# A change to a kernel

A Trainium2 kernel in raw Bass for eight cores. Each change is traced through the code before it is run; then its result is given, and at the end why.

## The inputs

From the reference program:

~~~python
D_MODEL = 1024
BATCH = 4
SEQ = 4096
DEPTH = 1
CHUNK = 64
HEAD_DIM = 64
FOX_HEADS = 8
FOX_WIDTH = FOX_HEADS * HEAD_DIM
SGU_GROUPS = 8
SGU_GROUP_DIM = 64
SGU_WIDTH = SGU_GROUPS * SGU_GROUP_DIM
SGU_LEN = 128
Q_BLOCK = 128
N_BRANCH = 2
D_FF = 4 * D_MODEL
IN_COLS = 3 * FOX_WIDTH + FOX_HEADS + 2 * SGU_WIDTH + N_BRANCH * D_MODEL
EPS = 1e-6
kernel_name = "hybrid_fox_gmlp_gated_block"
def setup_inputs(seed: int = 0) -> dict:
    key = jax.random.key(seed)
    ks = jax.random.split(key, 16)
    f32 = jnp.float32
    nrm = lambda k, shape, fan_in: jax.random.normal(k, shape, f32) * (fan_in ** -0.5)
    return {
        "x": jax.random.normal(ks[0], (BATCH, SEQ, D_MODEL), f32),
        "norm1_g": 1.0 + 0.02 * jax.random.normal(ks[1], (DEPTH, D_MODEL), f32),
        "w_in": nrm(ks[2], (DEPTH, D_MODEL, IN_COLS), D_MODEL),
        "b_f": jax.random.uniform(ks[3], (DEPTH, FOX_HEADS), f32, 1.0, 3.0),
        "ln_v_g": 1.0 + 0.02 * jax.random.normal(ks[4], (DEPTH, SGU_WIDTH), f32),
        "ln_v_b": 0.02 * jax.random.normal(ks[5], (DEPTH, SGU_WIDTH), f32),
        "w_sgu": nrm(ks[6], (DEPTH, SGU_GROUPS, SGU_LEN, SGU_LEN), SGU_LEN),
        "b_sgu": 1.0 + 0.1 * jax.random.normal(ks[7], (DEPTH, SGU_GROUPS, SGU_LEN), f32),
        "w_a": nrm(ks[8], (DEPTH, FOX_WIDTH, D_MODEL), FOX_WIDTH),
        "w_b": nrm(ks[9], (DEPTH, SGU_WIDTH, D_MODEL), SGU_WIDTH),
        "w_o": nrm(ks[10], (DEPTH, D_MODEL, D_MODEL), D_MODEL),
        "norm2_g": 1.0 + 0.02 * jax.random.normal(ks[11], (DEPTH, D_MODEL), f32),
        "w_up": nrm(ks[12], (DEPTH, D_MODEL, D_FF), D_MODEL),
        "w_down": nrm(ks[13], (DEPTH, D_FF, D_MODEL), D_FF),
        "normf_g": 1.0 + 0.02 * jax.random.normal(ks[14], (D_MODEL,), f32),
    }
~~~

## The kernel

This version passes the check below. Parts that the changes do not touch are left out, as marked.

~~~python
import contextlib
from collections import deque
import numpy as np
import concourse.bass as bass
import concourse.mybir as mybir
from concourse.bass_utils import run_bass_kernel_spmd
F32 = mybir.dt.float32
BF16 = mybir.dt.bfloat16
AF = mybir.ActivationFunctionType
ALU = mybir.AluOpType
D = 1024
T = 2048
NH = 8
# ... lines 14 to 37 left out
class Sched:
# ... lines 39 to 82 left out
    def emit(self, stack):
# ... lines 84 to 86 left out
        for e in self.ENGS:
            c = 0
            for o in self.ops[e]:
                if o.dma:
                    b = o.sem
                    if id(b) not in bufsems:
                        bufsems[id(b)] = stack.enter_context(nc.semaphore("d_" + b.name))
# ... lines 94 to 123 left out
KB = 1024
OFF_P = 0
OFF_T = 9 * KB
OFF_W = 19 * KB
OFF_HO = 43 * KB
OFF_VP = 75 * KB
# ... lines 130 to 132 left out
OFF_PT = 147 * KB + 512
# ... lines 134 to 138 left out
OFF_AS = 205 * KB + 512
OFF_MG = OFF_KP
# ... lines 141 to 145 left out
def build():
    nc = bass.Bass("TRN2", target_bir_lowering=False)
    dt_in = lambda n, s: nc.dram_tensor(n, s, F32, kind="ExternalInput").ap()
# ... lines 149 to 152 left out
    wmrg_d = dt_in("wmrg", [8, 128, 24 * 128])
# ... lines 154 to 165 left out
    qind_d = dt_in("qind", [NIND, T])
    out_d = nc.dram_tensor("out", [4, 128, 8 * 512], F32, kind="ExternalOutput").ap()
    scrt_d = nc.dram_tensor("scrt", [4, 128, 4096], BF16, kind="Internal").ap()
    scrk_d = nc.dram_tensor("scrk", [NH * NAUG, 4096], BF16, kind="Internal").ap()
    scrq_d = nc.dram_tensor("scrq", [NH * NAUG, T], BF16, kind="Internal").ap()
    st = contextlib.ExitStack()
    with st:
# ... lines 173 to 177 left out
        def reg(name, segs, parts=(0, 128)):
            assert name not in Bn, name
            b = Buf(name)
            for n2, (segs2, parts2) in ext.items():
                if parts[0] < parts2[1] and parts2[0] < parts[1]:
                    if any(o1 < o2 + l2 and o2 < o1 + l1 for o1, l1 in segs for o2, l2 in segs2):
                        b.alias.append(Bn[n2])
                        Bn[n2].alias.append(b)
# ... lines 186 to 188 left out
        def B(name):
            return Bn[name]
        def at(name, cols, dt, off, bufs=True, parts=(0, 128)):
            nb = cols * (4 if dt == F32 else 2)
            assert off + nb <= ARENA, name
            t = nc.alloc_sbuf_tensor_at(name, [128, cols], dt, offset=base + off)
            if bufs:
                reg(name, [(off, nb)], parts)
            return t
        pcur = [OFF_P]
        def palloc(name, cols, dt):
# ... lines 200 to 202 left out
            assert pcur[0] <= OFF_T
# ... lines 204 to 211 left out
        lng = palloc("lng", 512, F32)
        wsTb = palloc("wsTb", 8 * 128, BF16)
# ... lines 214 to 223 left out
        rstd = [at("rstd%d" % i, 512, F32, OFF_T + 2 * KB * i) for i in range(2)]
        yst = [at("yst%d" % i, 512, BF16, OFF_T + (4 + i) * KB) for i in range(2)]
        spt_all = at("spt_all", 256, F32, OFF_T + 6 * KB, False)
        for i in range(8):
            reg("spt%d" % i, [(OFF_T + 6 * KB + 128 * i, 128)])
        sm = OFF_T + 7 * KB
# ... lines 230 to 241 left out
        WV, WK, WQ = [at(n, 4096, BF16, OFF_W + 8 * KB * i) for i, n in enumerate(("WV", "WK", "WQ"))]
        hown = at("hown", 8 * T, BF16, OFF_HO, False)
        hprev = at("hprev", 8 * 512, BF16, OFF_HP, False)
        for kc in range(8):
            for I in range(4):
                reg("ho%d_%d" % (kc, I), [(OFF_HO + (kc * T + I * 512) * 2, 1024)])
            reg("hp%d" % kc, [(OFF_HP + kc * 1024, 1024)])
        VP = at("VP", 32 * 516, BF16, OFF_VP, False)
        reg("VPo", [(OFF_VP, 32 * 516 * 2)])
        for b_ in range(32):
            reg("VP%d" % b_, [(OFF_VP + b_ * 1032, 1032)])
        QT = at("QT", 4 * T, BF16, OFF_QT, False)
        for p in range(4):
            for I in range(4):
                reg("QT%d_%d" % (p, I), [(OFF_QT + (p * T + I * 512) * 2, 1024)])
                reg("ya%d_%d" % (p, I), [(OFF_QT + (p * T + I * 512) * 2, 1024)])
        yaT = QT
        KpT = [at("KpT%d" % i, 4096, BF16, OFF_KP + 8 * KB * i, False) for i in range(2)]
        QpT = [at("QpT%d" % i, T, BF16, OFF_QP + 4 * KB * i, False) for i in range(2)]
# ... lines 261 to 265 left out
        PT = [at("PT%d" % i, 1024, BF16, OFF_PT + 2 * KB * i) for i in range(3)]
        xbuf = [at("xbuf%d" % i, 8 * 512, F32, OFF_X0 + 16 * KB * i, False) for i in range(2)]
        for i in range(2):
            for hf in range(4):
                reg("xb%d%d" % (i, hf), [(OFF_X0 + 16 * KB * i + 4 * KB * hf, 4 * KB)])
        sq = at("sq", 8 * 512, BF16, OFF_SQ, False)
        for kc in range(8):
            reg("sq%d" % kc, [(OFF_SQ + KB * kc, KB)])
        kst = [at("kst%d" % i, 512, BF16, OFF_KS + KB * i) for i in range(4)]
        astg = [at("astg%d" % i, 512, BF16, OFF_AS + KB * i) for i in range(2)]
        WU, WSV = [at(n, 4096, BF16, OFF_W + 8 * KB * i) for i, n in enumerate(("WU", "WSV"))]
        lg = [at("lg%d" % i, 512, F32, OFF_X0 + 2 * KB * i if i < 20 else OFF_W + (16 + 2 * (i - 20)) * KB) for i in range(24)]
        Wg = [at("Wg%d" % i, 16 * 128, BF16, OFF_HP + 4 * KB * i) for i in range(2)]
        g32 = [at("g32%d" % i, 512, F32, OFF_VP + (16 + 2 * i) * KB) for i in range(4)]
        vln = [at("vln%d" % i, 512, BF16, OFF_VP + (24 + i) * KB) for i in range(4)]
        stmp = [at("stmp%d" % i, 512, F32, OFF_VP + (28 + 2 * i) * KB) for i in range(2)]
        uT = at("uT", 4 * T, BF16, OFF_VP, False)
        for I in range(4):
# ... lines 284 to 289 stand in the diff
        mergedT = at("mergedT", 8 * T, BF16, OFF_MG, False)
        for dc in range(8):
            for I in range(4):
                reg("mg%d_%d" % (dc, I), [(OFF_MG + (dc * T + I * 512) * 2, 1024)])
        sig = [[at("sig%d%d" % (i, j), 512, F32, OFF_VP + (16 + 4 * i + 2 * j) * KB) for j in range(2)] for i in range(2)]
        m1 = [[at("m1%d%d" % (i, j), 512, F32, OFF_VP + (24 + 4 * i + 2 * j) * KB) for j in range(2)] for i in range(2)]
        xres = [at("xres%d" % i, 512, F32, OFF_XR + 2 * KB * i if i < 3 else OFF_T + 2 * KB * (i - 2)) for i in range(7)]
        x1T = at("x1T", 8 * T, F32, OFF_HO, False)
        for dc in range(8):
            for I in range(4):
                reg("x1_%d_%d" % (dc, I), [(OFF_HO + (dc * T + I * 512) * 4, 2048)])
        h2T = at("h2T", 8 * T, BF16, OFF_H2, False)
        for kc in range(8):
            for I in range(4):
                reg("h2_%d_%d" % (kc, I), [(OFF_H2 + (kc * T + I * 512) * 2, 1024)])
        sq2 = at("sq2", 8 * 512, BF16, OFF_QT, False)
        for kc in range(8):
            reg("sq2_%d" % kc, [(OFF_QT + kc * 1024, 1024)])
        fup = [at("fup0", 4096, BF16, OFF_QT + 8 * KB), at("fup1", 4096, BF16, OFF_W)]
# ... lines 309 to 311 left out
        for i in range(2):
            for fc in range(4):
                reg("aT%d_%d" % (i, fc), [(OFF_MG + 4 * KB * i + fc * 1024, 1024)])
                reg("rl%d_%d" % (i, fc), [(OFF_MG + 8 * KB + 8 * KB * i + fc * 2048, 2048)])
        rs2 = at("rs2", 512, F32, OFF_T)
        ostg = [at("ostg%d" % i, 512, F32, OFF_T + 2 * KB * (i + 1)) for i in range(4)]
        pss = nc.alloc_psum_tensor("pss", [128, 8 * 512], F32)
        def ps(b, n=1):
            return pss[:, b * 512:(b + n) * 512]
        PB = []
# ... lines 322 to 324 left out
        for n_ in ["scrk%d" % i for i in range(8)] + ["scrq%d" % i for i in range(4)] + ["scrt%d_%d" % (p, i) for p in range(4) for i in range(8)]:
            Bn[n_] = Buf(n_)
        def mm(out, lhsT, rhs, start, stop, r, w):
            S.op("pe", lambda e, a=(out, lhsT, rhs, start, stop): e.matmul(a[0], a[1], a[2], start=a[3], stop=a[4]), r, w)
        def act(out, in_, func, r, w, scale=1.0, bias=None):
            if bias is None:
                S.op("act", lambda e, a=(out, in_, func, scale): e.activation(out=a[0], in_=a[1], func=a[2], scale=a[3]), r, w)
            else:
                S.op("act", lambda e, a=(out, in_, func, scale, bias): e.activation(out=a[0], in_=a[1], func=a[2], scale=a[3], bias=a[4]), r, w)
        def acopy(out, in_, r, w):
            S.op("act", lambda e, a=(out, in_): e.copy(a[0], a[1]), r, w)
        def tt(eng, out, in0, in1, op, r, w):
            S.op(eng, lambda e, a=(out, in0, in1, op): e.tensor_tensor(a[0], a[1], a[2], a[3]), r, w)
# ... lines 338 to 344 left out
        def memset(eng, ap, v, w, r=()):
            S.op(eng, lambda e, a=(ap, v): e.memset(a[0], a[1]), r, w)
        def ld(eng, out, in_, wbuf, r=()):
            S.dma(eng, lambda e, a=(out, in_): e.dma_start(out=a[0], in_=a[1]), r, [wbuf], wbuf)
        order = []
        for I in range(4):
            order += [(1, I), (0, I)]
        def xload(pos, eng="pool"):
            own, I = order[pos]
            src = xown_d if own else xprev_d
            i_ = pos % 2
            for hf in range(4):
                bf = B("xb%d%d" % (i_, hf))
                S.dma(eng, lambda e, a=(xbuf[i_][:, hf * 1024:(hf + 1) * 1024], src[I, :, hf * 1024:(hf + 1) * 1024]): e.dma_start(out=a[0], in_=a[1]),
                      [], [bf], bf if eng == "pool" else Buf("xs%d" % hf))
        memset("dve", epsT[:], EPS, [B("epsT")])
        ld("act", gains[:], gains_d[:, :], B("gains"))
        ld("act", bfb[:], bf_d[0:1, :].broadcast_to([128, 32]), B("bfb"))
        xload(0, "sp")
        ld("pool", onesb[:], cst_d[:, 256:384], B("onesb"))
        ld("pool", wf[:], wf_d[:, :], B("wf"))
        ld("pool", WV[:], wproj_d[0], B("WV"), [B("xb03")])
        xload(1)
        ld("pool", WK[:], wproj_d[1], B("WK"))
        ld("pool", WQ[:], wproj_d[2], B("WQ"))
        ld("sp", bexp[0:32, :], bexp_d[:, 0:32], B("bexp"))
        ld("sp", trif[:], cst_d[:, 128:256], B("trif"), [B("xb13")])
        ld("sp", onesf[:], cst_d[:, 256:384], B("onesf"))
        ld("pool", identb[:], cst_d[:, 0:128], B("identb"))
        ld("pool", trimaskb[:], cst_d[:, 384:512], B("trimaskb"))
        for kb in range(2):
            ld("pool", KpT[kb][64 + NAUG:KROWS, :], kind_d[:, :], B("Ki%d" % kb))
            ld("pool", QpT[kb][64 + NAUG:KROWS, :], qind_d[:, :], B("Qi%d" % kb))
        VP4 = VP[:, :].rearrange("p (b q c) -> p b q c", q=4, c=129)
        memset("dve", VP4[:, :, :, 64], 1.0, [B("VPo")])
# ... lines 380 to 386 left out
        def hsl(pos, kc, c0, n):
            own, I = order[pos]
            if own:
                return hown[:, kc * T + I * 512 + c0:kc * T + I * 512 + c0 + n]
            return hprev[:, kc * 512 + c0:kc * 512 + c0 + n]
        def hbuf(pos, kc):
            own, I = order[pos]
            return B("ho%d_%d" % (kc, I)) if own else B("hp%d" % kc)
# ... lines 395 to 402 left out
        def later(n, fn):
            late.append([n, fn])
# ... lines 405 to 407 left out
        def sq_q(pos):
            i_ = pos % 2
            def mk(kc):
                return (0.0, lambda: act(sq[:, kc * 512:(kc + 1) * 512], xbuf[i_][:, kc * 512:(kc + 1) * 512], AF.Square,
                                         [B("xb%d%d" % (i_, kc // 2))], [B("sq%d" % kc)]))
            return [mk(kc) for kc in range(8)]
        rdone, fdone = set(), set()
        def rms_q(pos):
            i_ = pos % 2
            c = {}
            def q(j):
                if j == 0:
                    c["b"] = fbank()
                pb = c["b"]
                for kc in range(4 * j, 4 * j + 4):
                    mm(ps(pb), onesb[:], sq[:, kc * 512:(kc + 1) * 512], kc == 0, kc == 7, [B("sq%d" % kc), B("onesb")], [PB[pb]])
                if j == 1:
                    def fin():
                        act(rstd[i_][:], ps(pb), AF.Ln, [PB[pb], B("epsT")], [B("rstd%d" % i_)], scale=1.0 / 1024.0, bias=epsT[:, 0:1])
                        act(rstd[i_][:], rstd[i_][:], AF.Exp, [B("rstd%d" % i_)], [B("rstd%d" % i_)], scale=-0.5)
                        rdone.add(pos)
                    later(1, fin)
            return [(4 * PASS, lambda: q(0)), (4 * PASS, lambda: q(1))]
        def stt_q(pos):
            i_ = pos % 2
            def mk(kc):
                return (0.0, lambda: stt_1(pos, kc))
            return [mk(kc) for kc in range(8)]
# ... lines 436 to 451 left out
        def v_q(pos, blk):
            own, I = order[pos]
            gb = (4 * own + I) * 4 + blk
            def mms(pv, kc):
                mm(ps(pv), hsl(pos, kc, blk * 128, 128), WV[:, kc * 512:(kc + 1) * 512], kc == 0, kc == 7, [hbuf(pos, kc), B("WV")], [PB[pv]])
            def evict(pv):
                pv4 = ps(pv).rearrange("p (q e d) -> p q e d", e=2, d=64)
                cp("dve", VP4[:, gb, :, 0:64], pv4[:, :, 0, :], [PB[pv]], [B("VP%d" % gb)])
                cp("dve", VP4[:, gb, :, 65:129], pv4[:, :, 1, :], [PB[pv]], [B("VP%d" % gb)])
            return unit_q(mms, evict)
        def f_q(pos):
            own, I = order[pos]
            ci = 4 * own + I
            def q():
                pb = fbank()
                for blk in range(4):
                    for kc in range(8):
                        mm(pss[:, pb * 512 + blk * 8:pb * 512 + blk * 8 + 8], hsl(pos, kc, blk * 128, 128), wf[:, kc * 8:(kc + 1) * 8],
                           kc == 0, kc == 7, [hbuf(pos, kc), B("wf")], [PB[pb]])
                tt("dve", zt[:], pss[:, pb * 512:pb * 512 + 32], bfb[:], ALU.add, [PB[pb], B("bfb")], [B("zt")])
                def fin():
                    act(et[:], zt[:], AF.Exp, [B("zt")], [B("et")], scale=-1.0)
                    act(spt_all[:, ci * 32:(ci + 1) * 32], et[:], AF.Ln, [B("et")], [B("spt%d" % ci)], bias=1.0)
                    fdone.add(pos)
                later(2, fin)
            return [(0.85, q)]
        ksn = [0]
        def kq_q(pos, p, isq):
            own, I = order[pos]
            ci = 4 * own + I
            wt, wn = (WQ, "WQ") if isq else (WK, "WK")
            def mms(pb, kc):
                mm(ps(pb), wt[:, kc * 512 + p * 128:kc * 512 + (p + 1) * 128], hsl(pos, kc, 0, 512), kc == 0, kc == 7, [hbuf(pos, kc), B(wn)], [PB[pb]])
            def evict(pb):
                if isq:
                    cp("dve", QT[:, p * T + I * 512:p * T + (I + 1) * 512], ps(pb), [PB[pb]], [B("QT%d_%d" % (p, I))])
                else:
                    ki = ksn[0] % 4
                    ksn[0] += 1
                    cp("dve", kst[ki][:], ps(pb), [PB[pb]], [B("kst%d" % ki)])
                    S.dma("sp", lambda e, a=(scrt_d[p, :, ci * 512:(ci + 1) * 512], kst[ki][:]): e.dma_start(out=a[0], in_=a[1]),
                          [B("kst%d" % ki)], [B("scrt%d_%d" % (p, ci))], B("kst%d" % ki))
            return unit_q(mms, evict)
# ... lines 495 to 499 left out
        def fin_tot(c):
            def q():
# ... lines 502 to 504 left out
                for h in range(8):
                    mm(pss[0:32, pb * 512 + h:pb * 512 + h + 1], sp3[:, :, h], onesf[:, 0:1], True, True, SPA + [B("onesf")], [PB[pb]])
                cp("dve", totT[0:32, :], pss[0:32, pb * 512:pb * 512 + 8], [PB[pb]], [B("totT")])
                t_b = totT[0:32, :].unsqueeze(1).broadcast_to([32, 4, 8])
                for o in range(2):
                    b0 = 16 * o + 4 * c
                    tt("dve", xfin[0:32, o * 32:(o + 1) * 32].rearrange("p (b h) -> p b h", h=8),
                       bexp[0:32, b0:b0 + 4].unsqueeze(2).broadcast_to([32, 4, 8]), t_b, ALU.mult, [B("bexp"), B("totT")], [B("xfin")])
            return [(0.5, q)]
        def fin_cum(c):
            def q():
                pb = fbank()
                o = pss[:, pb * 512:pb * 512 + 64]
                mm(o, trif[:], spo[:, :, c * 32:(c + 1) * 32], True, False, [B("trif"), B("spt%d" % c), B("spt%d" % (4 + c))], [PB[pb]])
                mm(o, onesf[0:32, :], xfin[0:32, :], False, True, [B("onesf"), B("xfin")], [PB[pb]])
                cp("dve", hia[:], o, [PB[pb]], [B("hia")])
                tt("dve", r1a[:], o, hia[:], ALU.subtract, [PB[pb], B("hia")], [B("r1a")])
                cp("dve", loa[:], r1a[:], [B("r1a")], [B("loa")])
                tt("dve", r2a[:], r1a[:], loa[:], ALU.subtract, [B("r1a"), B("loa")], [B("r2a")])
                cp("dve", lo2a[:], r2a[:], [B("r2a")], [B("lo2a")])
                for j, (tb, tn) in enumerate(((hia, "hia"), (loa, "loa"), (lo2a, "lo2a"))):
                    v = tb[:, :].rearrange("p (b h) -> p b h", h=8)
                    cp("dve", AK4[:, :, :, 3 + j], v, [B(tn)], [B("AK")])
                    ts("dve", AQ4[:, :, :, j], v[:, 4:8, :], -8.0, None, ALU.mult, ALU.bypass, [B(tn)], [B("AQ")])
            return [(0.5, q)]
        ac = [0]
        def fin_tr(c, kind):
            def q():
# ... lines 533 to 536 left out
                for b4 in range(4):
                    mm(pss[0:48, pb * 512 + b4 * 128:pb * 512 + (b4 + 1) * 128], src[:, (b0 + b4) * 48:(b0 + b4 + 1) * 48], identb[:], True, True,
# ... lines 539 to 547 left out
        def headload(n):
            I, h = divmod(n, NH)
            kb, p, r0 = n % 2, h // 2, 64 * (h % 2)
            w = 512 * (I + 1)
            o2 = lambda ap: ap.rearrange("p (o t) -> p o t", o=2)[:, :, 0:w]
            cs = [o * 4 + i for o in range(2) for i in range(I + 1)]
            qs = slice(I * 512, (I + 1) * 512)
            ld("sp", o2(KpT[kb][0:64, :]), o2(scrt_d[p, r0:r0 + 64, :]), B("Kd%d" % kb), [B("scrt%d_%d" % (p, ci)) for ci in cs])
            ld("sp", QpT[kb][0:64, qs], QT[r0:r0 + 64, p * T + I * 512:p * T + (I + 1) * 512], B("Qd%d" % kb), [B("QT%d_%d" % (p, I))])
            ld("sp", o2(KpT[kb][64:64 + NAUG, :]), o2(scrk_d[h * NAUG:(h + 1) * NAUG, :]), B("Ka%d" % kb), [B("scrk%d" % ci) for ci in cs])
            ld("sp", QpT[kb][64:64 + NAUG, qs], scrq_d[h * NAUG:(h + 1) * NAUG, qs], B("Qa%d" % kb), [B("scrq%d" % I)])
        def lg_q(dc, I, j):
            li = (dc * 4 + I) * 2 + j
            wg = Wg[dc % 2]
            def mms(pb, kc):
                mm(ps(pb), wg[:, j * 1024 + kc * 128:j * 1024 + (kc + 1) * 128], hown[:, kc * T + I * 512:kc * T + (I + 1) * 512], kc == 0, kc == 7,
                   [B("Wg%d" % (dc % 2)), B("ho%d_%d" % (kc, I))], [PB[pb]])
            def evict(pb):
                cp("dve", lg[li][:], ps(pb), [PB[pb]], [B("lg%d" % li)])
            return unit_q(mms, evict)
        def gload(dc):
            ld("pool", Wg[dc % 2][:], wmrg_d[dc][:, 1024:3072], B("Wg%d" % (dc % 2)))
        def sv_q(b):
            I, q_ = divmod(b, 4)
            def mms(pb, kc):
                mm(ps(pb), hown[:, kc * T + b * 128:kc * T + (b + 1) * 128], WSV[:, kc * 512:(kc + 1) * 512], kc == 0, kc == 7,
                   [B("ho%d_%d" % (kc, I)), B("WSV")], [PB[pb]])
            def evict(pb):
                gt, gB = g32[b % 4], B("g32%d" % (b % 4))
                s6, s6B, b4 = st6[b % 2], B("st6%d" % (b % 2)), b % 4
                act(gt[:], ps(pb), AF.Gelu, [PB[pb]], [gB])
                S.op("dve", lambda e, a=(s6[:, 0:6], gt[:]): e.bn_stats(a[0], a[1]), [gB], [s6B])
                S.op("dve", lambda e, a=(mv[b4][:, 0:2], s6[:, 0:6]): e.bn_aggr(a[0], a[1]), [s6B], [B("mv%d" % b4)])
                ts("dve", tv[b4][:], mv[b4][:, 1:2], EPS, None, ALU.add, ALU.bypass, [B("mv%d" % b4)], [B("tv%d" % b4)])
# ... lines 582 to 590 stand in the diff
            I, cc = divmod(n, 4)
            def mms(pb, kc):
                mm(ps(pb), WU[:, kc * 512 + cc * 128:kc * 512 + (cc + 1) * 128], hown[:, kc * T + I * 512:kc * T + (I + 1) * 512],
                   kc == 0, kc == 7, [B("WU"), B("ho%d_%d" % (kc, I))], [PB[pb]])
            def evict(pb):
                act(uT[:, cc * T + I * 512:cc * T + (I + 1) * 512], ps(pb), AF.Gelu, [PB[pb]], [B("uT%d_%d" % (I, q_)) for q_ in range(4)])
            return unit_q(mms, evict)
        def mix_q(b):
            def q():
                while b not in vdone:
                    late.popleft()[1]()
                pb = fbank()
                vl, vB = vln[b % 4], B("vln%d" % (b % 4))
                i2 = b % 2
                for g in range(8):
                    pr, gp = g // 2, g % 2
                    mm(pss[gp * 64:(gp + 1) * 64, pb * 512 + pr * 128:pb * 512 + (pr + 1) * 128], vl[:, g * 64:(g + 1) * 64],
                       wsTb[:, g * 128:(g + 1) * 128], True, True, [vB, B("wsTb")], [PB[pb]])
                tt("dve", stmp[i2][:], ps(pb), bsT[:], ALU.add, [PB[pb], B("bsT")], [B("stmp%d" % i2)])
                uv = uT[:, :].rearrange("p (c t) -> p c t", t=T)[:, :, b * 128:(b + 1) * 128]
                uB = B("uT%d_%d" % (b // 4, b % 4))
                tt("dve", uv, stmp[i2][:, :].rearrange("p (c t) -> p c t", t=128), uv, ALU.mult, [B("stmp%d" % i2), uB], [uB])
            return [(0.6, q)]
        def bias2():
            pb = fbank()
            for g in range(8):
                pr, gp = g // 2, g % 2
                mm(pss[gp * 64:(gp + 1) * 64, pb * 512 + pr * 128:pb * 512 + (pr + 1) * 128], onesb[:, 0:64], wsTb[:, g * 128:(g + 1) * 128], True, True,
                   [B("onesb"), B("wsTb")], [PB[pb]])
            for pr in range(4):
# ... lines 621 to 627 stand in the diff
                out.append(q)
                out += pieces[:per]
                pieces = pieces[per:]
            return out + pieces
        def step_fill(it):
            if it[0] > 0.0 and late:
                for l_ in late:
                    l_[0] -= 1
                rest = []
                while late:
                    l_ = late.popleft()
                    if l_[0] <= 0:
                        l_[1]()
                    else:
                        rest.append(l_)
                late.extend(rest)
            it[1]()
            return it[0]
        def run(qs):
            for it in qs:
                step_fill(it)
        def ev(fn):
# ... lines 650 to 656 stand in the diff
        run(sq_q(0) + rms_q(0))
        flush_late()
        run(stt_q(0))
        xload(2)
        run(v_q(0, 0) + v_q(0, 1) + sq_q(1) + v_q(0, 2) + v_q(0, 3) + f_q(0))
        run(rms_q(1))
        flush_late()
        run(stt_q(1))
        xload(3)
        run(v_q(1, 0) + f_q(1) + v_q(1, 1) + v_q(1, 2) + fin_tot(0) + v_q(1, 3))
# ... lines 667 to 705 stand in the diff
                qs += weave(t1, sq_q(o + 2), 2)
                qs += rms_q(o + 2)
                qs += weave(t2, stt_q(o + 2), 2)
# ... lines 709 to 715 stand in the diff
                    qs += ev(lambda: xload(e + 4))
            else:
                qs += t1 + t2 + [("pair", (c, 2))]
# ... lines 719 to 725 stand in the diff
                for I in range(4):
                    for j in range(2):
                        qs += lg_q(dc, I, j)
# ... lines 729 to 734 stand in the diff
        for c in range(1, 4):
            fill.extend(chunk_list(c))
            if c == 1:
                fill.extend(ev(small_loads))
            fill.append(("win", c))
        fill.extend(lg_list())
        fill.append(("win", 4))
        done = set()
        def pop_fill():
            it = fill.popleft()
            if isinstance(it[0], str):
                done.add(it)
                return 0.0
            return step_fill(it)
        def ensure(marker):
            while marker not in done:
                pop_fill()
        def slab(blk, h):
            b0 = blk * 516 + (h // 2) * 129 + 64 * (h % 2)
            return VP[:, b0:b0 + 65]
        steps = []
        for n in range(4 * NH):
            I = n // NH
# ... lines 758 to 763 left out
            for gi, g in enumerate(gl):
                steps.append((n, g, gi, gi == len(gl) - 1, 2 if gi < len(gl) - 1 else 1))
        G = len(steps)
        def emit_S(k):
            n, g, gi, last, nb = steps[k]
            I = n // NH
            if gi == 0:
                if n % NH == 0 and I > 0:
                    ensure(("ready", I))
            kb = n % 2
            for j, q0, bi, co, dg in g:
                pb = 2 * (k % 2) + bi
                w = 512 - q0
                mm(pss[:, pb * 512 + co:pb * 512 + co + w], KpT[kb][0:KROWS, j * 128:(j + 1) * 128],
                   QpT[kb][0:KROWS, I * 512 + q0:(I + 1) * 512], True, not dg,
                   [B(n_ + "%d" % kb) for n_ in ("Kd", "Ka", "Ki", "Qd", "Qa", "Qi")], [PB[pb]])
                if dg:
                    mm(pss[:, pb * 512 + co:pb * 512 + co + 128], identb[:], trimaskb[:], False, True,
                       [B("identb"), B("trimaskb")], [PB[pb]])
        def emit_E(k):
            n, g, gi, last, nb = steps[k]
            sb = 2 * (k % 2)
            act(PT[k % 3][:, 0:512 * nb], ps(sb, nb), AF.Exp, [PB[sb + i] for i in range(nb)], [B("PT%d" % (k % 3))], scale=0.125)
        pend = []
        def emit_PV(k):
            n, g, gi, last, nb = steps[k]
            I, h = divmod(n, NH)
            yb = 4
            first = gi == 0
            tot = [(s_, qb) for s_ in g for qb in range(s_[1] // 128, 4)]
# ... lines 794 to 800 stand in the diff
                y3 = pss[:, yb * 512:yb * 512 + 260].rearrange("p (q c) -> p q c", c=65)
                dc_, d0 = (0, 1) if e else (64, 0)
                S.op("dve", lambda e_, a=(rec[ri][:, :], y3[:, :, dc_]): e_.reciprocal(a[0], a[1]), [PB[yb]], [B("rec%d" % ri)])
                tt("dve", yst[yi][:, :].rearrange("p (q c) -> p q c", c=128)[:, :, 64 * e:64 * e + 64], y3[:, :, d0:d0 + 64],
                   rec[ri][:, :].unsqueeze(2).broadcast_to([128, 4, 64]), ALU.mult, [PB[yb], B("rec%d" % ri)], [B("yst%d" % yi)])
                if e:
                    def tr():
                        p = h // 2
                        tb = fbank()
                        for qb in range(4):
                            mm(pss[:, tb * 512 + qb * 128:tb * 512 + (qb + 1) * 128], yst[yi][:, qb * 128:(qb + 1) * 128], identb[:], True, True,
                               [B("yst%d" % yi), B("identb")], [PB[tb]])
                        cp("dve", yaT[:, p * T + I * 512:p * T + (I + 1) * 512], ps(tb), [PB[tb]], [B("ya%d_%d" % (p, I))])
                    pend.append((k + 2, tr))
        wsum = [0.0] * 4
        for s_ in steps:
            wsum[s_[0] // NH] += 0.94 if s_[4] == 2 else 0.52
        cost_w, cur, wi = [0.0] * 4, 0.0, 0
        for it in fill:
            if it[0] == "win":
                cost_w[wi] = cur
                wi += 1
                cur = 0.0
            elif not isinstance(it[0], str):
                cur += it[0]
        frac = [1.0, 1.0, 1.0, 0.93]
        emit_S(0)
        emit_S(1)
        acc = 0.0
        for k in range(G):
# ... lines 831 to 843 stand in the diff
            if I < 3 and fill and fill[0] == ("win", I + 1):
# ... lines 845 to 850 stand in the diff
                p_[1]()
            if k + 1 < G and steps[k + 1][0] // NH != I:
                ensure(("win", I + 1))
                acc = 0.0
                if I == 2:
                    gload(0)
                    gload(1)
        while fill:
            pop_fill()
        flush_late()
        while pend:
# ... lines 862 to 912 stand in the diff
            ld("pool", fup[s][:], wup_d[e8], B("fup%d" % s))
            ld("pool", fdn[s][:], wdn_d[e8], B("fdn%d" % s))
        def xsl(kc, I):
            return x1T[:, kc * T + I * 512:kc * T + (I + 1) * 512]
        def normA(I):
            for kc in range(8):
                act(sq2[:, kc * 512:(kc + 1) * 512], xsl(kc, I), AF.Square, [B("x1_%d_%d" % (kc, I))], [B("sq2_%d" % kc)], scale=1.0 / 32.0)
        def normB_pieces(I, gfn, dst_fn, dstB_fn, post=None):
            def pre():
                for kc in range(8):
                    mm(ps(7), onesb[:], sq2[:, kc * 512:(kc + 1) * 512], kc == 0, kc == 7, [B("sq2_%d" % kc), B("onesb")], [PB[7]])
                act(rs2[:], ps(7), AF.Ln, [PB[7], B("epsT")], [B("rs2")], bias=epsT[:, 0:1])
                act(rs2[:], rs2[:], AF.Exp, [B("rs2")], [B("rs2")], scale=-0.5)
            def mk(kc):
                def piece():
                    stt(dst_fn(kc), xsl(kc, I), gfn(kc), rs2[:], ALU.mult, ALU.mult, [B("x1_%d_%d" % (kc, I)), B("rs2"), B("gains")], [dstB_fn(kc)])
# ... lines 929 to 932 left out
        def rms2_pieces(I):
            return normB_pieces(I, g2, lambda kc: h2T[:, kc * T + I * 512:kc * T + (I + 1) * 512], lambda kc: B("h2_%d_%d" % (kc, I)))
        ffn_load(0)
        k = 0
        for I in range(4):
            pcs = rms2_pieces(I - 1) if I >= 1 else []
            for dc in range(8):
# ... lines 940 to 942 left out
                ld("sp", xr[:], xown_d[I, :, dc * 512:(dc + 1) * 512], xrB)
                for kc in range(8):
                    mm(ps(pb), Wo[:, kc * 1024 + dc * 128:kc * 1024 + (dc + 1) * 128], mergedT[:, kc * T + I * 512:kc * T + (I + 1) * 512],
                       kc == 0, kc == 7, [B("Wo%d" % (kc // 4)), B("mg%d_%d" % (kc, I))], [PB[pb]])
                tt("dve", xsl(dc, I), ps(pb), xr[:], ALU.add, [PB[pb], xrB], [B("x1_%d_%d" % (dc, I))])
# ... lines 948 to 953 left out
        def ffn_up(n):
            e8, I = divmod(n, 4)
            s = e8 % 2
            a2 = n % 2
            for fc in range(4):
                for kc in range(8):
                    mm(ps(fc), fup[s][:, kc * 512 + fc * 128:kc * 512 + (fc + 1) * 128], h2T[:, kc * T + I * 512:kc * T + (I + 1) * 512],
                       kc == 0, kc == 7, [B("fup%d" % s), B("h2_%d_%d" % (kc, I))], [PB[fc]])
                act(rl[a2][:, fc * 512:(fc + 1) * 512], ps(fc), AF.Relu, [PB[fc]], [B("rl%d_%d" % (a2, fc))])
                tt("pool", aT[a2][:, fc * 512:(fc + 1) * 512], rl[a2][:, fc * 512:(fc + 1) * 512], rl[a2][:, fc * 512:(fc + 1) * 512], ALU.mult,
                   [B("rl%d_%d" % (a2, fc))], [B("aT%d_%d" % (a2, fc))])
        def ffn_down(n, mid=None):
            mid = list(mid) if mid else []
            e8, I = divmod(n, 4)
            s = e8 % 2
            a2 = n % 2
            for dc in range(8):
                pb = 4 + dc % 4
                for fc in range(4):
                    mm(ps(pb), fdn[s][:, fc * 1024 + dc * 128:fc * 1024 + (dc + 1) * 128], aT[a2][:, fc * 512:(fc + 1) * 512],
                       fc == 0, fc == 3, [B("fdn%d" % s), B("aT%d_%d" % (a2, fc))], [PB[pb]])
                tt("dve", xsl(dc, I), ps(pb), xsl(dc, I), ALU.add, [PB[pb], B("x1_%d_%d" % (dc, I))], [B("x1_%d_%d" % (dc, I))])
# ... lines 976 to 1016 left out
def make_in_maps(x, norm1_g, w_in, b_f, ln_v_g, ln_v_b, w_sgu, b_sgu, w_a, w_b, w_o, norm2_g, w_up, w_down, normf_g):
# ... lines 1018 to 1020 left out
    g3 = np.concatenate([f(norm1_g)[0].reshape(8, 128).T, f(norm2_g)[0].reshape(8, 128).T, f(normf_g).reshape(8, 128).T], axis=1)
# ... lines 1022 to 1047 left out
        before = (glob[:, None] < glob[None, :]).astype(np.float32)
# ... lines 1049 to 1071 left out
~~~

## The check

Each version is built for the chip and then run in the instruction-level simulator with its race detector on. The run must end, and the outputs must be finite and agree with the reference within bounds. A version can fail by a data race, a semaphore race, a deadlock, NaN or inf, wrong values, a read of memory that it has not written, or a refusal by the build. The simulator fills memory that was never written with NaN and refuses most reads of bytes that still belong to an earlier tile. The race detector takes semaphore waits and drains, with what follows from them, as order. Queue order serves between TensorE's matmuls and transposes, except in the row-tile case below; on another engine it does not order a compute instruction's write after an earlier compute instruction's read, whatever the distance. It also counts as data races, when nothing orders them, two engines on one PSUM bank and 32-partition quadrant, reads included; two matmuls from different row tiles of one tiling mode into one bank and quadrant; and two Pool instructions in which different Q7 cores both read or both write the same 16 partitions, the cores being counted from each operand's start partition. A wait on an engine's compute instruction covers its earlier compute instructions. Most reads of SBUF or PSUM bytes last written under another tensor's name are refused, padding included.

## Change 1, to the kernel above

~~~diff
--- before.py
+++ after.py
@@ -284,6 +284,7 @@
             for q_ in range(4):
                 reg("uT%d_%d" % (I, q_), [(OFF_VP + (c * T + I * 512 + q_ * 128) * 2, 256) for c in range(4)])
         Wb = [at("Wb%d" % i, 24 * 128, BF16, OFF_HP + 6 * KB * i) for i in range(2)]
+        Ws = [at("Ws%d" % i, 1024, BF16, OFF_T + 2 * KB * i) for i in range(3)]
         Wo = at("Wo", 8192, BF16, OFF_W, False)
         for i in range(2):
             reg("Wo%d" % i, [(OFF_W + 8 * KB * i, 8 * KB)])
@@ -582,9 +583,9 @@
                 tt("pool", rsv[b4][:], tv[b4][:], mhalf[:], ALU.pow, [B("tv%d" % b4), B("mhalf")], [B("rsv%d" % b4)])
                 def nrm():
                     ts("dve", gt[:], gt[:], mv[b4][:, 0:1], rsv[b4][:, 0:1], ALU.subtract, ALU.mult, [gB, B("mv%d" % b4), B("rsv%d" % b4)], [gB])
-                    tt("dve", vln[b4][:], gt[:], lng[:], ALU.mult, [gB, B("lng")], [B("vln%d" % b4)])
+                    tt("pool", vln[b4][:], gt[:], lng[:], ALU.mult, [gB, B("lng")], [B("vln%d" % b4)])
                     vdone.add(b)
-                later(2, nrm)
+                later(4, nrm)
             return unit_q(mms, evict)
         vdone = set()
         def u_q(n):
@@ -621,7 +622,11 @@
                 stt(bsT[:, pr * 128:(pr + 1) * 128], pss[:, pb * 512 + pr * 128:pb * 512 + (pr + 1) * 128], lnbT[:, pr:pr + 1], bsT[:, pr * 128:(pr + 1) * 128],
                     ALU.mult, ALU.add, [PB[pb], B("lnbT"), B("bsT")], [B("bsT")])
         def bundle(dc):
-            ld("pool", Wb[dc % 2][:], wmrg_d[dc], B("Wb%d" % (dc % 2)))
+            if dc < NLG:
+                ld("pool", Ws[dc][:], wmrg_d[dc][:, 0:1024], B("Ws%d" % dc))
+            else:
+                ld("pool", Wb[dc % 2][:], wmrg_d[dc], B("Wb%d" % (dc % 2)))
+        NLG = 3
         def weave(qs, pieces, per):
             out, pieces = [], list(pieces)
             for q in qs:
@@ -650,7 +655,6 @@
             return [(0.0, fn)]
         def small_loads():
             ld("pool", wsTb[:], wsT_d[:, :], B("wsTb"))
-            memset("dve", wsTb[64:128, :].rearrange("p (g i) -> p g i", i=128)[:, :, 0:64], 0.0, [B("wsTb")], [B("wsTb")])
             ld("sp", lng[:], lnv_d[0:1, :].broadcast_to([128, 512]), B("lng"))
             ld("sp", lnbT[:], lnbT_d[:, :], B("lnbT"))
             ld("sp", bsT[:], bsgu_d[:, :], B("bsT"))
@@ -667,39 +671,36 @@
         run(kq_q(0, 0, False) + fin_cum(0) + kq_q(1, 0, False) + kq_q(0, 1, False) + fin_tr(0, 0) + kq_q(0, 2, False) + fin_tr(0, 1) + fin_tr(0, 2))
         run(kq_q(0, 0, True))
         headload(0)
-        run(kq_q(0, 3, False) + kq_q(1, 1, False) + kq_q(1, 2, False) + kq_q(1, 3, False))
         headload(1)
-        run(weave(kq_q(0, 1, True) + kq_q(0, 2, True) + kq_q(0, 3, True), sq_q(2), 2))
+        run(weave(kq_q(0, 3, False) + kq_q(1, 1, False) + kq_q(1, 2, False) + kq_q(1, 3, False), sq_q(2), 1))
+        run(kq_q(0, 1, True) + rms_q(2))
+        run(weave(kq_q(0, 2, True) + kq_q(0, 3, True), stt_q(2), 2))
+        xload(4)
         flush_late()
         ring[:] = [5, 6, 7]
         def chunk_list(c):
             o, e = 2 * c, 2 * c + 1
             qs = []
             if c == 1:
-                qs += rms_q(o)
-                qs += weave(rms_q(o)[:0], [], 1)
-                qs += stt_q(o) + ev(lambda: xload(o + 2)) + sq_q(e)
-                qs += f_q(o) + kq_q(o, 0, False)
-                qs += rms_q(e)
-                qs += weave(kq_q(o, 0, True) + kq_q(o, 1, False), stt_q(e), 2)
+                qs += weave(kq_q(o, 0, False) + kq_q(o, 0, True), sq_q(e), 2)
+                qs += f_q(o) + rms_q(e)
+                qs += weave(v_q(o, 0) + kq_q(o, 1, False), stt_q(e), 2)
                 qs += ev(lambda: xload(e + 2))
             else:
-                qs += kq_q(o, 0, False)
+                qs += kq_q(o, 0, False) + v_q(o, 0)
             qs += f_q(e)
             qs += kq_q(e, 0, False)
-            qs += v_q(o, 0)
+            qs += v_q(o, 1)
             qs += fin_tot(c)
-            qs += v_q(o, 1)
+            qs += v_q(o, 2)
             qs += fin_cum(c)
-            qs += v_q(o, 2)
             qs += v_q(o, 3)
+            qs += kq_q(o, 1, False) if c > 1 else []
             for kind in range(3):
                 qs += fin_tr(c, kind)
                 qs += v_q(e, kind)
             qs += v_q(e, 3)
             qs += [("ready", c)]
-            if c > 1:
-                qs += kq_q(o, 1, False)
             t1 = kq_q(e, 1, False) + kq_q(o, 1, True) + [("pair", (c, 1))]
             t2 = kq_q(o, 2, False) + kq_q(e, 2, False) + kq_q(o, 2, True)
             if c < 3:
@@ -709,7 +710,7 @@
                 if c < 2:
                     qs += ev(lambda: xload(o + 4))
                 qs += [("pair", (c, 2))]
-                qs += weave(f_q(o + 2) + kq_q(o, 3, False) + kq_q(e, 3, False), sq_q(e + 2), 2)
+                qs += weave(kq_q(o, 3, False) + kq_q(e, 3, False), sq_q(e + 2), 2) + f_q(o + 2)
                 qs += rms_q(e + 2)
                 qs += weave(kq_q(o, 3, True) + [("pair", (c, 3))] + kq_q(o + 2, 0, True), stt_q(e + 2), 2)
                 if c < 2:
@@ -719,7 +720,6 @@
                 qs += kq_q(o, 3, False) + kq_q(e, 3, False) + kq_q(o, 3, True)
                 qs += [("pair", (c, 3))]
             return qs
-        NLG = 3
         def lg_list():
             qs = []
             for dc in range(NLG):
@@ -729,6 +729,7 @@
                 if dc + 2 < NLG:
                     qs += ev(lambda dc=dc: gload(dc + 2))
                 if dc == 0:
+                    qs += ev(lambda: memset("pool", wsTb[64:128, :].rearrange("p (g i) -> p g i", i=128)[:, :, 0:64], 0.0, [B("wsTb")], [B("wsTb")]))
                     qs += ev(lambda: (ld("pool", WU[:], wproj_d[3], B("WU")), ld("pool", WSV[:], wproj_d[4], B("WSV"))))
             return qs
         fill = deque()
@@ -794,7 +795,7 @@
             for i, ((j, q0, bi, co, dg), qb) in enumerate(tot):
                 o0 = bi * 512 + co + qb * 128 - q0
                 mm(pss[:, yb * 512 + qb * 65:yb * 512 + (qb + 1) * 65], PT[k % 3][:, o0:o0 + 128], slab(j, h),
-                   first and i == 0, last and i == len(tot) - 1, [B("VP%d" % j), B("VPo"), B("PT%d" % (k % 3))], [PB[yb]])
+                   first and i == 0, last and i == len(tot) - 1, [B("VP%d" % j), B("PT%d" % (k % 3))], [PB[yb]])
             if last:
                 e = h % 2
                 ri, yi = n % 2, (n // 2) % 2
@@ -831,13 +832,6 @@
             n, g, gi, last, nb = steps[k]
             I, h = divmod(n, NH)
             emit_E(k)
-            if gi == 1 and n >= 1 and n + 1 < 4 * NH:
-                In, hn = divmod(n + 1, NH)
-                if In > 0:
-                    ensure(("ready", In))
-                    if hn >= 2:
-                        ensure(("pair", (In, hn // 2)))
-                headload(n + 1)
             acc += cost_w[I] / wsum[I] / frac[I] * (0.94 if nb == 2 else 0.52)
             while fill and acc > 0.0 and not (fill[0] == ("win", I + 1) and I < 3):
                 acc -= pop_fill()
@@ -845,6 +839,14 @@
                 acc = min(acc, 0.0)
             if k + 2 < G:
                 emit_S(k + 2)
+                n2 = steps[k + 2][0] + 2
+                if steps[k + 2][3] and n2 < 4 * NH:
+                    In, hn = divmod(n2, NH)
+                    if In > 0:
+                        ensure(("ready", In))
+                        if hn >= 2:
+                            ensure(("pair", (In, hn // 2)))
+                    headload(n2)
             emit_PV(k)
             for p_ in [p_ for p_ in pend if p_[0] <= k]:
                 pend.remove(p_)
@@ -862,51 +864,60 @@
             pend.pop(0)[1]()
         ring[:] = [0, 1, 2, 3, 5, 6, 7, 4]
         rk[0] = 0
-        bundle(0)
-        bundle(1)
+        for dc in range(NLG + 2):
+            bundle(dc)
         run(ev(bias2))
         for b in range(16):
             run(sv_q(b) + u_q(b))
             if b >= 3 and b % 4 == 3:
-                run(mix_q(b - 3) + (mix_q(b - 2)))
-            elif b >= 4 and b % 4 == 0:
-                run(mix_q(b - 2))
-            elif b >= 4 and b % 4 == 1:
-                run(mix_q(b - 2))
-        run(mix_q(14) + mix_q(15))
-        k = 0
-        for dc in range(8):
-            wt, wB = Wb[dc % 2], B("Wb%d" % (dc % 2))
-            if dc == 1:
+                run(mix_q(b - 3))
+            elif b >= 4 and b % 4 < 3:
+                run(mix_q(b // 4 * 4 - 3 + b % 4))
+        mk_ = [0]
+        def merge_unit(dc, I):
+            st_ = dc < NLG
+            wt, wB = (Ws[dc], B("Ws%d" % dc)) if st_ else (Wb[dc % 2], B("Wb%d" % (dc % 2)))
+            p0 = 4 * (mk_[0] % 2)
+            k2 = mk_[0] % 2
+            mk_[0] += 1
+            if not st_:
+                for j in range(2):
+                    for kc in range(8):
+                        mm(ps(p0 + 2 + j), wt[:, 1024 + j * 1024 + kc * 128:1024 + j * 1024 + (kc + 1) * 128], hown[:, kc * T + I * 512:kc * T + (I + 1) * 512],
+                           kc == 0, kc == 7, [wB, B("ho%d_%d" % (kc, I))], [PB[p0 + 2 + j]])
+            for kc in range(4):
+                mm(ps(p0), wt[:, kc * 128:(kc + 1) * 128], yaT[:, kc * T + I * 512:kc * T + (I + 1) * 512], kc == 0, kc == 3,
+                   [wB, B("ya%d_%d" % (kc, I))], [PB[p0]])
+            for kc in range(4):
+                mm(ps(p0 + 1), wt[:, 512 + kc * 128:512 + (kc + 1) * 128], uT[:, kc * T + I * 512:kc * T + (I + 1) * 512], kc == 0, kc == 3,
+                   [wB] + [B("uT%d_%d" % (I, q_)) for q_ in range(4)], [PB[p0 + 1]])
+            for j in range(2):
+                li = (dc * 4 + I) * 2 + j
+                if st_:
+                    act(sig[k2][j][:], lg[li][:], AF.Sigmoid, [B("lg%d" % li)], [B("sig%d%d" % (k2, j))])
+                else:
+                    act(sig[k2][j][:], ps(p0 + 2 + j), AF.Sigmoid, [PB[p0 + 2 + j]], [B("sig%d%d" % (k2, j))])
+            for j in range(2):
+                tt("dve", m1[k2][j][:], sig[k2][j][:], ps(p0 + j), ALU.mult, [B("sig%d%d" % (k2, j)), PB[p0 + j]], [B("m1%d%d" % (k2, j))])
+            tt("pool", mergedT[:, dc * T + I * 512:dc * T + (I + 1) * 512], m1[k2][0][:], m1[k2][1][:], ALU.add,
+               [B("m1%d0" % k2), B("m1%d1" % k2)], [B("mg%d_%d" % (dc, I))])
+        merge_unit(0, 0)
+        merge_unit(0, 1)
+        run(mix_q(13) + mix_q(14))
+        merge_unit(0, 2)
+        run(mix_q(15))
+        merge_unit(1, 0)
+        merge_unit(1, 1)
+        merge_unit(1, 2)
+        merge_unit(0, 3)
+        merge_unit(1, 3)
+        for dc in range(2, 8):
+            if dc == 3:
                 for i in range(2):
                     ld("pool", Wo[:, i * 4096:(i + 1) * 4096], wo_d[i], B("Wo%d" % i))
             for I in range(4):
-                p0 = 4 * (k % 2)
-                k2 = k % 2
-                k += 1
-                hs = lambda kc: hown[:, kc * T + I * 512:kc * T + (I + 1) * 512]
-                st_ = dc < NLG
-                for kc in range(0 if st_ else 8):
-                    mm(ps(p0 + 2), wt[:, 1024 + kc * 128:1024 + (kc + 1) * 128], hs(kc), kc == 0, kc == 7, [wB, B("ho%d_%d" % (kc, I))], [PB[p0 + 2]])
-                for kc in range(0 if st_ else 8):
-                    mm(ps(p0 + 3), wt[:, 2048 + kc * 128:2048 + (kc + 1) * 128], hs(kc), kc == 0, kc == 7, [wB, B("ho%d_%d" % (kc, I))], [PB[p0 + 3]])
-                for kc in range(4):
-                    mm(ps(p0 + 1), wt[:, 512 + kc * 128:512 + (kc + 1) * 128], uT[:, kc * T + I * 512:kc * T + (I + 1) * 512], kc == 0, kc == 3,
-                       [wB] + [B("uT%d_%d" % (I, q_)) for q_ in range(4)], [PB[p0 + 1]])
-                for kc in range(4):
-                    mm(ps(p0), wt[:, kc * 128:(kc + 1) * 128], yaT[:, kc * T + I * 512:kc * T + (I + 1) * 512], kc == 0, kc == 3,
-                       [wB, B("ya%d_%d" % (kc, I))], [PB[p0]])
-                for j in range(2):
-                    li = (dc * 4 + I) * 2 + j
-                    if st_:
-                        act(sig[k2][j][:], lg[li][:], AF.Sigmoid, [B("lg%d" % li)], [B("sig%d%d" % (k2, j))])
-                    else:
-                        act(sig[k2][j][:], ps(p0 + 2 + j), AF.Sigmoid, [PB[p0 + 2 + j]], [B("sig%d%d" % (k2, j))])
-                tt("dve", m1[k2][1][:], sig[k2][1][:], ps(p0 + 1), ALU.mult, [B("sig%d1" % k2), PB[p0 + 1]], [B("m1%d1" % k2)])
-                tt("dve", m1[k2][0][:], sig[k2][0][:], ps(p0), ALU.mult, [B("sig%d0" % k2), PB[p0]], [B("m1%d0" % k2)])
-                tt("pool", mergedT[:, dc * T + I * 512:dc * T + (I + 1) * 512], m1[k2][0][:], m1[k2][1][:], ALU.add,
-                   [B("m1%d0" % k2), B("m1%d1" % k2)], [B("mg%d_%d" % (dc, I))])
-            if dc + 2 < 8:
+                merge_unit(dc, I)
+            if dc >= NLG and dc + 2 < 8:
                 bundle(dc + 2)
         def ffn_load(e8):
             s = e8 % 2
~~~

### Trace

1. Hunks in order.
 - New `Ws[0..2]`, 1024 BF16 columns at `OFF_T + 2*KB*i`.
 - `sv_q`: the `vln` multiply goes from DVE to Pool, and `later(2, nrm)` becomes `later(4, nrm)`.
 - `bundle(dc)`: dc 0..2 load `Ws`, the others load `Wb[dc % 2]`. `NLG = 3` moves up.
 - The `wsTb` memset moves from `small_loads` (DVE) to `lg_list` (Pool).
 - The prologue now runs `rms_q(2)`, `stt_q(2)` and `xload(4)`. `headload(1)` comes earlier and `chunk_list` is reordered.
 - `emit_PV` drops `B("VPo")`.
 - `headload` runs two heads ahead, after the last `emit_S` of a head.
 - The tail starts with five bundles, has a new `mix_q` schedule, and interleaves `merge_unit` with the last `mix_q` calls.

2. `Ws`. Each is 1024 x 2 = 2048 bytes, so the three fill OFF_T to OFF_T + 6 KiB. `rstd0/1` fill the first 4 KiB and `yst0/1` the next 2. `sm` starts at +7 KiB. The bundles come after `while pend`, so the last `yst` reads have been emitted. `xres3`, `xres4` and `rs2` reuse the space in a later phase, and `reg` links the aliases. The load takes `wmrg_d[dc][:, 0:1024]`, F32 into BF16, from the Pool queue. The Trainium skill's DMA page ties a casting DMA to GpSimd, so that is legal. `merge_unit` with `st_` reads only columns 0..1023 of `wt`. Closed.

3. `Wb`. `bundle(3)` fills Wb1 and `bundle(4)` fills Wb0. After dc = 3, 4, 5 the calls fetch 5, 6, 7 into Wb1, Wb0, Wb1, each after its reader has been emitted. dc 0..2 never touch `Wb`. The count is right.

4. Pool multiply. `gt`, `lng` and `vln` are all SBUF, which Pool may access. The scheduler sees `gB` written by the DVE `ts` and then read on Pool, a declared dependency. Could `later(4)` let `g32[b % 4]` be reused too soon? Between `sv_q(b)` and `sv_q(b+4)` lie the pieces of seven units, at least seven costed pieces if each unit has one. The body of `unit_q` is left out. `mix_q(b)` also pops `late` until `b in vdone`.

5. `wsTb`. The load is in chunk 1's small loads, and the memset on partitions 64..127 follows in `lg_list` after dc = 0. `bias2` and `mix_q` come after both. It writes the same bytes under the same name, so the readers find masked weights.

6. Prologue and chunks.
 - `rms_q(2)` follows all eight pieces of `sq_q(2)`. `sq_q(3)` comes in chunk 1, after those matmuls.
 - `stt_q(2)` writes position 2, `(1, 1)`, which is in `hown`; `xload(4)` follows it. Whether `stt_1` forces the deferred `rstd` is in left-out lines, though `rdone` exists for it.
 - `stt_q(3)` overwrites `hprev` after every `v_q(1, ..)` and `kq_q(1, ..)`.
 - In chunk 1, `v_q(o, 0..3)` and `v_q(e, 0..3)` each appear once before `("ready", 1)`. For c > 1 `kq_q(o, 1, False)` appears once, now before `ready`. Every unit is accounted for.

7. `VPo`. The DVE memset of the ones column precedes every DVE eviction into `VP%d`. A PE wait on such an eviction covers the earlier DVE instruction. The removed dependency leaves nothing open.

8. `headload`. Heads 0 and 1 load in the prologue after `scrt` for p = 0, chunks 4 and 0. When the last S step of head 0 has been emitted, n2 = 2 loads into kb = 0; the reads of `KpT[0]` precede it in emission, so the scheduler has its write-after-read. For n2 = 8, `ensure(("ready", 1))` runs first; for n2 = 10, `ensure(("pair", (1, 1)))`. The last is n2 = 31, after head 29's last S. Slots alternate properly.

9. `mix_q` schedule. b = 3 runs mix 0; b = 4, 5, 6 run 4-3+0 = 1, then 2, 3; b = 7 runs 4; b = 8, 9, 10 run 5, 6, 7; b = 11 runs 8; b = 12, 13, 14 run 9, 10, 11; b = 15 runs 12. So mix m comes after sv m+3 and before sv m+4, and `vln[m % 4]` is still intact. For mix 4 the `uT` columns need u 4..7, queued by b = 7. Left for after the loop: 13, 14, 15.

10. Tail. The order is `merge_unit(0, 0)`, `merge_unit(0, 1)`, then `run(mix_q(13) + mix_q(14))`. Does a merge touch what mix 13 reads? Mix 13 reads `vln[13 % 4]` = vln1, at `OFF_VP + (24 + 1) * KB`, bytes +25 to +26 KiB. The merge temporaries are `m1[i][j]` at `OFF_VP + (24 + 4*i + 2*j) * KB`, 2 KiB each:
 - m1[0][0]: +24..26 KiB, over vln0 and vln1.
 - m1[0][1]: +26..28 KiB, over vln2 and vln3.
 - m1[1][0] and m1[1][1]: +28..32 KiB, over stmp0 and stmp1.

 `merge_unit(0, 0)` has k2 = 0, and its `tt("dve", m1[k2][j][:], ...)` writes both m1[0] tiles over all four `vln` slots.

11. Could the `vln1` write still come after the merge? nrm(13) was queued with count 4. The costed pieces of u13, mix 10, sv14, u14 and mix 11 follow inside the loop, so it has been emitted. `merge_unit` calls `mm` and `act` directly and does not advance `late`. `mix_q(13)` only checks `13 in vdone`; nothing rewrites vln1. Its matmul therefore names vln1 while the bytes were last written as `m100`.

12. Do alias links save it? They order the m1 write after earlier `vln` accesses and, at most, the matmul after m1. Order does not bring block 13's data back. Mix 14 (vln2) suffers likewise. `sig[k2][j]` at +16..24 KiB also covers all four `g32`, so a still pending nrm(15) would read g323 after `sig11` took +22..24 KiB. Mix 15 reads vln3, lost to m1[0][1], or rewritten from that spoiled g323.

13. Rest of the tail. `Wo` loads at dc = 3 into OFF_W..+16 KiB, over WU and WSV, which have been fully read. lg20..23 are at OFF_W + 16 KiB and above, clear of it. PSUM banks 0..7 alternate in two groups of four by `mk_[0] % 2`. Nothing further.

14. Weighing. The slot schedules, `headload` and `Ws` hold. The certain fault is the first merges overwriting `vln1..3` before mix 13..15 read them, on every schedule since program order itself is wrong. The simulator should refuse the read of bytes belonging to another tensor before wrong values can be compared. The forecast is a stale-tile read.

Verdict before the run: it reads memory that it has not written, or goes out of bounds (chance of passing: 4 in 100).

### Result

The version read memory that it had not written, or went out of bounds.

~~~text
RuntimeError: Attempt to read data for sbuf tensor vln1_146 (id: 110) accessed memory that's potentially conflicting with
  - m100_163 (line 194, 
~~~

## Trying a fix

Steps 10 to 12 found this: vln1_146 is mix 13's operand and m100_163 is m1[0][0]; the message is cut after "line 194". One repair that keeps the interleaving is to keep vln outside the merge temporaries and emit nrm(15) before sig11 takes g323. Space under the dead PT tiles keeps the interleaving.

~~~diff
--- before.py
+++ after.py
@@ -278,5 +278,5 @@
         Wg = [at("Wg%d" % i, 16 * 128, BF16, OFF_HP + 4 * KB * i) for i in range(2)]
         g32 = [at("g32%d" % i, 512, F32, OFF_VP + (16 + 2 * i) * KB) for i in range(4)]
-        vln = [at("vln%d" % i, 512, BF16, OFF_VP + (24 + i) * KB) for i in range(4)]
+        vln = [at("vln%d" % i, 512, BF16, OFF_PT + KB * i) for i in range(4)]
         stmp = [at("stmp%d" % i, 512, F32, OFF_VP + (28 + 2 * i) * KB) for i in range(2)]
         uT = at("uT", 4 * T, BF16, OFF_VP, False)
@@ -903,4 +903,5 @@
                [B("m1%d0" % k2), B("m1%d1" % k2)], [B("mg%d_%d" % (dc, I))])
         merge_unit(0, 0)
+        flush_late()
         merge_unit(0, 1)
         run(mix_q(13) + mix_q(14))
~~~

The four vln tiles take 4 of the 6 KiB of PT, dead once attention ends, and reg links the aliases. KpT is live beside PT, so mg0 and mg1 cannot reach it. The flush reads g323 before sig11 lands, and mix rewrites stmp wholly after m1[1]. Left are an unseen Wb overlap, since OFF_HP is not printed, and a race hidden by the early stop, such as the Pool memset from partition 64. Both look unlikely. Chance of passing: 83 in 100.

The patched version passed the check.

The pass confirms that vln in the PT space and the added `flush_late()` together are enough; the patched version was not run on a chip. This cures the fault and keeps the interleaving. It gives up the postponement of a still pending nrm(15) past `merge_unit(0, 1)`. Whether one was pending rests on the left-out `unit_q`, and the flush was not tested alone. That OFF_HP leaves PT clear of Wb was a guess at left-out lines.

## Why change 1 failed

The deciding rule is the check's refusal of bytes last written under another tensor's name. Alias links order accesses and restore no data. Before the change, `run(mix_q(14) + mix_q(15))` stood ahead of every merge and protected the overlap. A chip would be harmed too: by the code's own order the bytes hold gate products when mix 13 reads them. A chip was not run.

The trace in hindsight. The forecast of a stale-tile read was right. Step 10 decided it with the byte ranges, and step 11 named the pair.

Step 12 is false in "or rewritten from that spoiled g323": if the left-out `unit_q` evicts within its own pieces and each unit has a costed piece, the count of 4 on nrm(15) runs out by mix 14 at the latest, over u15, mix 12, mix 13 and mix 14. `merge_unit(0, 2)` then has k2 = 0 again and writes m1[0][1] over +26..28 KiB before mix 15, so vln3 is lost even if it was rewritten.

The pending nrm(15) in step 12 and the piece counts in steps 4 and 11 rest on `unit_q`. The first run stopped at vln1 and does not settle them. The patched version is free of both hazards: no merge temporary lies over vln, and the flush emits any pending nrm(15) before `merge_unit(0, 1)` writes sig11.

To carry over. When units of a later phase are moved ahead of the last units of an earlier one, compare the byte ranges of the later phase's temporaries with every buffer that the delayed units still read. Alias dependencies order the accesses but do not preserve the data.
